# A change to a kernel

A Trainium2 kernel in Tile. Each change is traced through the code before it is run; then its result is given, and at the end why.

## The inputs

From the reference program:

~~~python
D_MODEL = 1024
BATCH = 1
SEQ = 512
DEPTH = 1
CHUNK = 64
Q_BLOCK = 128
CONV_DIM = D_MODEL // 2
CONV_WIDTH = 3
N_HEADS = 8
NOPE_DIM = 64
ROPE_DIM = 32
V_DIM = 64
Q_LORA = 384
KV_LORA = 256
ROPE_THETA = 10000.0
D_FF = 2816
PLE_DIM = 256
EPS = 1e-6
QK_DIM = NOPE_DIM + ROPE_DIM
SPLIT_SIZES = (CONV_DIM, CONV_DIM, CONV_DIM, Q_LORA, KV_LORA, ROPE_DIM, D_MODEL, D_MODEL)
N_IN = CONV_DIM * 3 + Q_LORA + KV_LORA + ROPE_DIM + 2 * D_MODEL
DEPTH_2 = 2
N_MIXERS = 3
EXPAND = 2
D_INNER = EXPAND * D_MODEL
GLA_HEADS = 4
GLA_DK = D_MODEL // GLA_HEADS
GLA_DV = D_INNER // GLA_HEADS
GLA_RANK = 16
GLA_GATE_NORM = 16.0
GLA_CHUNK = 64
DSA_HEADS = 16
DSA_HEAD_DIM = D_INNER // DSA_HEADS
IDX_HEADS = 8
IDX_DIM = 64
TOPK_MAX = 256
ATTN_SCALE = DSA_HEAD_DIM ** -0.5
INDEX_SCALE = (IDX_HEADS ** -0.5) * (IDX_DIM ** -0.5)
CONV_WIDTH_2 = 31
ROPE_THETA_2 = 500000.0
DSA_ROT_DIM = DSA_HEAD_DIM // 4
IDX_ROT_DIM = IDX_DIM // 4
ALPHA = (2 * DEPTH_2) ** 0.25
NORM_EPS = 1e-5
def setup_inputs(seed=0):
    out = dict(first_inputs(seed))
    for name, value in second_inputs(seed + 1).items():
        if name != "x":
            out[name + "_2"] = value
    return out
def setup_inputs(seed=0):
    import zlib
    import numpy as np
    out = dict(_drawn_inputs(seed))
    spreads = {}
    factors = {'g_q_lat': 8.0,
     'g_kv_lat': 7.359,
     'b_ffn_conv': 7.149,
     'gla_b_a_2': 7.194,
     'gla_gn_g_2': 8.0}
    for name, (base, spread) in spreads.items():
        noise = np.random.default_rng([zlib.crc32(name.encode()), seed]).standard_normal(out[name].shape)
        drawn = base * np.exp(spread * noise) if base else spread * noise
        out[name] = __import__('jax').numpy.asarray(drawn.astype(out[name].dtype))
    for name, factor in factors.items():
        out[name] = (out[name] * factor).astype(out[name].dtype)
    return out
~~~

## The kernel

This version passes the check below. Parts that the changes do not touch are left out, as marked.

~~~python
from contextlib import ExitStack, contextmanager
import numpy as np
import concourse.bass as bass
import concourse.tile as tile
from concourse import mybir
F32 = mybir.dt.float32
F32R = mybir.dt.float32r
I32 = mybir.dt.int32
BF16 = mybir.dt.bfloat16
U32 = mybir.dt.uint32
AF = mybir.ActivationFunctionType
OP = mybir.AluOpType
AX = mybir.AxisListType
S = 512
D = 1024
NB = 4
DC = D // 128
D_FF = 2816
FC = D_FF // 128
EPS = 1e-6
LN_EPS = 1e-5
ALPHA = 4.0 ** 0.25
QK_SCALE = 96.0 ** -0.5
ATTN_SCALE = 128.0 ** -0.5
INDEX_SCALE = (8 ** -0.5) * (64 ** -0.5)
TOPK = 128
# ... lines 27 to 32 stand in the diff
ORDER = mybir.DependencyInfo(mybir.DependencyClass.NoSync, mybir.DependencyReason.DATA)
ORDERED = "ordered"
WBUFS = 8
TMP = 6
VEC = {}
_n = 0
for _name, _w in (("g_mix_pre", 8), ("conv_a", 12), ("g_q_lat", 3), ("g_kv_lat", 2), ("g_mix_post", 8),
# ... lines 40 to 51 left out
def con_array():
    c = np.zeros((128, NCON), np.float32)
    p = np.arange(128)
# ... lines 55 to 57 left out
    dec = np.concatenate([f, k > m, k <= m], axis=1) / 16.0
    c[:, CON["decay"]:CON["decay"] + 384] = dec
    f32 = np.float32
    inv1 = f32(1) / (f32(10000.0) ** (np.arange(16, dtype=f32) * f32(2.0 / 32)))
    inv2 = f32(500000.0) ** (-np.arange(0, 32, 2, dtype=f32) / f32(32))
    inv3 = f32(500000.0) ** (-np.arange(0, 16, 2, dtype=f32) / f32(16))
    inv = np.zeros((128, 2), f32)
# ... lines 65 to 71 stand in the diff
    inv[0:32, 1], off[0:32, 1] = i2, 0.25
    inv[32:64, 1] = i2 * sgn
    inv[64:80, 1], off[64:80, 1] = np.concatenate([inv3, inv3]), 0.25
    inv[96:112, 1] = np.concatenate([-inv3, inv3])
    c[:, CON["inv"]:CON["inv"] + 2] = inv
    c[:, CON["off"]:CON["off"] + 2] = off
    c[:, CON["offpi"]:CON["offpi"] + 2] = np.where(off > 0, f32(np.pi / 2), f32(0))
# ... lines 79 to 81 left out
def program(tc, a, out, upto=99):
    nc = tc.nc
    top = ExitStack()
    wp = top.enter_context(tc.tile_pool(name="wp", bufs=4, reuse_waits="tile"))
    cp = top.enter_context(tc.tile_pool(name="cp", bufs=1, reuse_waits="tile"))
    sp = top.enter_context(tc.tile_pool(name="sp", bufs=2, reuse_waits="tile"))
    pp = top.enter_context(tc.tile_pool(name="pp", bufs=1, space=bass.MemoryType.PSUM))
    pe = nc.tensor
    class Engine:
        def __init__(self, eng):
            self.eng, self.last = eng, None
        def __getattr__(self, name):
            f = getattr(self.eng, name)
            def call(*args, **kw):
                r = f(*args, **kw).ins
                if ORDERED in self.state:
                    if self.last is not None:
                        tc.add_manual_dep(r, self.last.name, ORDER, reason="order of the program")
                    self.last = r
# ... lines 101 to 106 stand in the diff
        Engine.state.add(ORDERED)
        yield
        Engine.state.clear()
    top.enter_context(tc.manual_schedule(engines={mybir.EngineType.PE}))
    BUFS = {"mm": 3, "s": 2, "t": 2, "o": 1}
    def bank(tag):
        return pp.tile([128, S], F32, name="ps_" + tag, tag=tag, bufs=BUFS[tag])
    def tmp(name, dt=F32):
        return sp.tile([128, S], dt, name=name, tag="tmp", bufs=TMP)
    def f32v(x):
        return x.bitcast(F32)
    def copy(o_, i_, scale=1.0):
        act.activation(o_, i_, AF.Copy, scale=scale)
    def sub(o_, x, y):
        dve.tensor_tensor(o_, x, y, op=OP.subtract)
    def mul(o_, x, y):
        dve.tensor_tensor(o_, x, y, op=OP.mult)
    def add(o_, x, y):
        dve.tensor_tensor(o_, x, y, op=OP.add)
    def split(hi, lo, src, g=None):
        if g is None:
            copy(hi, src)
            sub(lo, src, f32v(hi))
        else:
            copy(hi, src, scale=g)
            dve.scalar_tensor_tensor(lo, src, g, f32v(hi), op0=OP.mult, op1=OP.subtract)
    class Slab:
        def __init__(self, ap, cols):
            self.cols, self.parts = cols, []
            self.step = 512 if cols % 384 else 384
            self.raw = wp.tile([128, 1024], F32, name="raw", tag="raw", bufs=4)
            with tc.high_priority(offset=AHEAD):
                nc.sync.dma_start(self.raw[:, :cols], ap)
        def split(self, n=2):
            for _ in range(min(n, -(-self.cols // self.step) - len(self.parts))):
                with tc.high_priority(offset=AHEAD):
                    self.part()()
            return self
        def part(self):
            c = len(self.parts) * self.step
            n = min(self.step, self.cols - c)
            hi = wp.tile([128, 512], F32R, name="whi", tag="whi", bufs=WBUFS)
            lo = wp.tile([128, 512], F32R, name="wlo", tag="wlo", bufs=WBUFS)
            self.parts.append((hi, lo))
            copy(hi[:, :n], self.raw[:, c:c + n])
            return lambda: sub(lo[:, :n], self.raw[:, c:c + n], f32v(hi[:, :n]))
        def __call__(self, c, m):
            i, o = c // self.step, c % self.step
            assert o + m <= self.step
# ... lines 156 to 161 stand in the diff
        for k in range(k0, n if k1 is None else k1):
            hi, lo = w(off + m * k, m)
            rh, rl = (t_[:, cs] for t_ in xs[k])
            three = [(hi, rh), (hi, rl), (lo, rh)]
            if lo_first:
                three = three[2:] + three[:2]
            for i, (l_, r_) in enumerate(three):
                pe.matmul(ps[:m, cs], l_, r_, start=(k == 0 and i == 0), stop=(k == n - 1 and i == 2))
    def proj(w, off, xs, m=128, tag="mm", cs=FULL):
        ps = bank(tag)
        part(ps, w, off, xs, m, cs=cs)
        return ps[:, cs]
    def proj_abreast(tiles, xs, tags=("mm", "mm", "mm")):
        pss = [bank(tag) for tag, _ in zip(tags, tiles)]
        for k in range(len(xs)):
            for ps, (w, off, m) in zip(pss, tiles):
                part(ps, w, off, xs, m, k, k + 1)
        return pss
    def mm3(ps, terms, i0=0, i1=None):
        n = len(terms)
        for i, ((lh, ll), (rh, rl)) in list(enumerate(terms))[i0:i1]:
# ... lines 183 to 185 left out
    class Stream:
        def __init__(self, steps=()):
            self.steps = list(steps)
        def run(self, n=1):
            for _ in range(min(n, len(self.steps))):
                self.steps.pop(0)()
        def drain(self):
            self.run(len(self.steps))
    drp = top.enter_context(tc.tile_pool(name="drp", bufs=1, space=bass.MemoryType.DRAM))
# ... lines 195 to 203 left out
    copy(cp.tile([128, 1], F32, name="warm"), ones)
# ... lines 205 to 209 left out
    X = cp.tile([128, DC, S], F32, name="X")
    XH = cp.tile([128, DC, S], F32R, name="XH")
    XL = cp.tile([128, DC, S], F32R, name="XL")
    xs = [(XH[:, c, :], XL[:, c, :]) for c in range(DC)]
    class Acc:
        def __init__(self, name):
            self.t = sp.tile([128, S], F32, name="acc_" + name, tag="acc", bufs=2)
            self.begun = set()
        def begin(self, cs):
            new = not self.begun & {cs.start, "all"}
            self.begun.add("all" if cs == FULL else cs.start)
            return new
        def add(self, src, cs=FULL):
            if self.begin(cs):
                dve.tensor_copy(self.t[:, cs], src)
            else:
                add(self.t[:, cs], self.t[:, cs], src)
        def square(self, src, cs=FULL):
            if self.begin(cs):
                act.activation(self.t[:, cs], src, AF.Square)
                return lambda: None
            q = tmp("sq")[:, cs]
            act.activation(q, src, AF.Square)
            return lambda: add(self.t[:, cs], self.t[:, cs], q)
        def add_square(self, src, cs=FULL):
            self.square(src, cs)()
        def total(self, ps, c, blocks=range(NB)):
            for i, b in enumerate(blocks):
                pe.matmul(ps[:, c + i:c + i + 1], self.t[:, b * 128:(b + 1) * 128], ones, start=True, stop=True)
    def small(name, w=NB):
        return sp.tile([128, w], F32, name=name, tag=name, bufs=2)
    def rsqrt(v, name, w=NB):
        y = small(name, w)
        t = small(name + "_t", w)
        steps = [lambda: dve.tensor_scalar(y.bitcast(I32), v.bitcast(I32), -0.5, float(0x5F3759DF), op0=OP.mult,
                                           op1=OP.add)]
        steps += [lambda: dve.scalar_tensor_tensor(t, y, -0.5, v, op0=OP.mult, op1=OP.mult),
                  lambda: mul(t, t, y),
                  lambda: dve.scalar_tensor_tensor(y, t, 1.5, y, op0=OP.add, op1=OP.mult)] * 3
        return y, steps
    def rms(acc, n, eps, name, blocks=range(NB), tag="t", steps=None):
        w = len(blocks)
        ps = bank(tag)
# ... lines 253 to 255 left out
        more = [lambda: dve.tensor_scalar(v, ps[:, 0:w], 1.0 / n, eps, op0=OP.mult, op1=OP.add)] + more
        if steps is None:
            run(more)
        else:
            steps += more
        return y
    def run(steps):
        for f in steps:
            f()
    def spread(*rs):
        ps = bank("t")
        cols = [r[:, b:b + 1] for r in rs for b in range(r.shape[1])]
        for b, r in enumerate(cols):
            pe.matmul(ps[:, b * 128:(b + 1) * 128], r.to_broadcast([128, 128]), ident, start=True, stop=True)
        return ps
    def seam(tail, stats, norm, fills, ws, xs_, m0=128, before=0, chain=0, ahead=1):
        blocks = (range(0, NB // 2), range(NB // 2, NB))
        for t_ in tail:
            t_(HALVES[0])
        for t_ in tail[:ahead]:
            t_(HALVES[1])
        steps = []
        r = stats(blocks[0], steps)
        run(steps)
        for t_ in tail[ahead:]:
            t_(HALVES[1])
        for n in range(2):
            for w in ws[:3 - n]:
                w.split(1)
        late_parts = {3: ws[2], 6: ws[3], 7: ws[3]}
        run(fills[:before])
        ps_ = spread(*r)
        fills = fills[before:]
        kb = round(9.5 + chain - 4 / 3 * len(fills))
        pss = [bank(tag) for tag in ("s", "s", "mm", "mm")]
        steps = []
        def some(n=1):
            run(steps[:n])
            del steps[:n]
        def chunks(cs, ps_, after):
            late = []
            for c in range(DC):
# ... lines 298 to 301 left out
                run(late)
                some()
                late = then + after(c)
            run(late)
# ... lines 306 to 309 left out
        def after_a(c):
# ... lines 311 to 313 left out
            if c == 1:
                r = stats(blocks[1], steps)
            return (late_parts[c].part(),) if c in late_parts else ()
        with ordered():
            chunks(HALVES[0], ps_, after_a)
            some(len(steps))
# ... lines 320 to 326 left out
    def pt_view(t_, t):
        v = t_[:, t * 128:(t + 1) * 128]
        return bass.AP(tensor=v.tensor, offset=v.offset, ap=[v.ap[0], [384, t + 1], [1, 128]])
    def pt_tiles(pool, bufs, w=1664):
        hi = pool.tile([128, w], F32R, name="pthi", tag="pthi", bufs=bufs)
        lo = pool.tile([128, w], F32R, name="ptlo", tag="ptlo", bufs=bufs)
        for t_ in (hi, lo):
            nc.gpsimd.memset(t_[:, 1408:1536].bitcast(F32), 0.0)
        return hi, lo
    def pt_terms(pt, j):
        c0 = min(j, 2) * 128
        return c0, tuple(t_[:, j * 384 + c0:j * 384 + S] for t_ in pt)
    def weighted(ps, m, vs, pt):
        for i, (a_, b_) in enumerate(((0, 0), (1, 0), (0, 1))):
# ... lines 341 to 350 stand in the diff
        for j in range(t + 1):
            pe.transpose(ps[:, j * 128:(j + 1) * 128], p_[:, j * 128:(j + 1) * 128], ident)
        pv = ps[:, :n].rearrange("p (j c) -> p j c", c=128)
        hi, lo = pt_view(pt[0], t), pt_view(pt[1], t)
        copy(hi, pv)
        sub(lo, pv, f32v(hi))
    def angles(dst, pos, i):
        ang, n_ = tmp("ang"), tmp("turn")
        magic = 12582912.0
        dve.tensor_scalar(ang, pos, ccol("inv", i), None, op0=OP.mult)
        dve.tensor_scalar(n_, ang, float(np.float32(1 / (2 * np.pi))), ccol("off", i), op0=OP.mult, op1=OP.add)
        dve.tensor_scalar(n_, n_, magic, None, op0=OP.add)
        dve.tensor_scalar(n_, n_, magic, None, op0=OP.subtract)
        for c in COS_STEPS:
            dve.scalar_tensor_tensor(ang, n_, -c, ang, op0=OP.mult, op1=OP.add)
        dve.tensor_scalar(ang, ang, ccol("offpi", i), 3.1415925, op0=OP.add, op1=OP.min)
        dve.tensor_scalar(ang, ang, -3.1415925, None, op0=OP.max)
        act.activation(dst, ang, AF.Sin)
    class Emb:
        def __init__(self, name, pt_ap, w_ap):
            self.name, self.pt_ap, self.w_ap = name, pt_ap, w_ap
            self.E, self.away = None, {}
        def load(self, pool, tags=None):
            self.x = []
            for k in range(2):
                pr = tmp("pr")
                nc.sync.dma_start(pr, self.pt_ap[:, k * S:(k + 1) * S])
                names = [f"{self.name}{p}{k}" for p in "hl"]
                h_, l_ = (pool.tile([128, S], F32R, name=n, tag=t, bufs=b) for n, (t, b) in
                          zip(names, tags or [(n, 1) for n in names]))
                split(h_, l_, pr)
                self.x.append((h_, l_))
        def hold(self, pool):
            self.E = pool.tile([128, DC, S], F32, name="E" + self.name, bufs=1)
            for i, d in self.away.items():
                nc.sync.dma_start(self.E[:, i, :], d)
        def steps(self, *tiles):
            ws = {j: slab(self.w_ap[j // 2][:, j % 2 * 512:j % 2 * 512 + 512], 512)
                  for j in sorted({i // 2 for i in tiles})}
            return [lambda i=i: self.tile(i, ws[i // 2]) for i in tiles]
        def step(self, *tiles):
            run(self.steps(*tiles))
        def tile(self, i, w):
            ps = proj(w, (i % 2) * 256, self.x)
            if self.E is None:
                t_ = tmp("eaway")
                copy(t_, ps)
                self.away[i] = drp.tile([128, S], F32, name=f"{self.name}d{i}", bufs=1)
                nc.sync.dma_start(self.away[i], t_)
            else:
                copy(self.E[:, i, :], ps)
    def pool(stack, name, side=None, bufs=1):
        return stack.enter_context(tc.tile_pool(name=name, bufs=bufs, reuse_waits="tile", side=side))
# ... lines 404 to 410 left out
    att = ExitStack()
    ap_ = pool(att, "att")
    xin, w_in = a["xT"], a["w_in"]
    w_first = []
    for c0, c1 in ((0, 1), (1, 2), (2, 4), (4, 6), (6, 8)):
        with tc.high_priority(offset=AHEAD):
            nc.sync.dma_start(X[:, c0:c1, :], xin[:, c0 * S:c1 * S].rearrange("p (a b) -> p a b", b=S))
        w = slab(a["w_lat"][:, c0 * 384:c1 * 384], (c1 - c0) * 384)
        for i in range(c0, c1):
            split(XH[:, i, :], XL[:, i, :], X[:, i, :], vcol("g_mix_pre", i))
            w_first.append(lambda c, m, w=w, k=i - c0: w(k * 384 + c, m))
    acc = Acc("x")
    for c in range(DC):
        acc.add_square(X[:, c, :])
    QNH = ap_.tile([128, 3, S], F32R, name="QNH")
    QNL = ap_.tile([128, 3, S], F32R, name="QNL")
    KVH = ap_.tile([128, 2, S], F32R, name="KVH")
    KVL = ap_.tile([128, 2, S], F32R, name="KVL")
    accq, acck = Acc("q"), Acc("kv")
    for i, ps in enumerate(proj_abreast([(lambda c, m, i=i: w_first[c // 128](128 * i, m), 0, 128)
                                         for i in range(3)], xs)):
        split(QNH[:, i, :], QNL[:, i, :], ps, vcol("g_q_lat", i))
        accq.add_square(ps)
    for i in range(2):
        ps = proj(slab(w_in[i], 1024), 0, xs, tag="s")
# ... lines 436 to 442 stand in the diff
    def latent(acc_, n, name):
        ps_ = bank("t")
        acc_.total(ps_, 0)
        v = small(name + "_v")
        dve.scalar_tensor_tensor(v, ps_[:, 0:NB], 1.0 / n, r_u2, op0=OP.mult, op1=OP.mult)
        dve.tensor_scalar(v, v, EPS, None, op0=OP.add)
        r, steps = rsqrt(v, name)
        run(steps)
# ... lines 451 to 457 stand in the diff
    srq = small("srq")
    nsrq = small("nsrq")
    rq = latent(accq, 384, "rq")
    dve.tensor_scalar(srq, rq, QK_SCALE, None, op0=OP.mult)
    dve.tensor_scalar(nsrq, rq, -QK_SCALE, None, op0=OP.mult)
    rk = latent(acck, 256, "rk")
    posi, pos1 = tmp("posi", I32), tmp("pos1")
    nc.scalar.dma_start(posi, a["pos1"].to_broadcast([128, S]))
# ... lines 466 to 496 stand in the diff
            if k0 == 0:
                st["ps"] = bank("mm")
                st["w"] = slab(w_in[3 + 3 * c], 1024)
            part(st["ps"], st["w"], 0, xs, 128, k0, k1)
            if k1 == DC:
                st["ac"] = tmp("ac")
                copy(st["ac"], st["ps"])
        def x_half(k0, k1):
            if k0 == 0:
                st["ps"] = bank("mm")
                st["w"] = slab(w_in[4 + 3 * c], 1024)
            part(st["ps"], st["w"], 0, xs, 128, k0, k1)
            if k1 == DC:
                mul(st["ac"], st["ps"], st["ac"])
        def b_half(k0, k1):
            if k0 == 0:
                st["ps"] = bank("mm")
                st["w"] = slab(w_in[5 + 3 * c], 1024)
# ... lines 515 to 527 stand in the diff
    fill.run(4)
# ... lines 529 to 543 stand in the diff
    def mla_k(p):
        ps_ = proj(slab(a["w_kv_k"][:, p * 256:(p + 1) * 256], 256), 0, kvn)
        kf = tmp("kf")
        mul(kf, ps_, rkb)
# ... lines 548 to 560 stand in the diff
            MX[h] = [small(n_ + str(h % 2)) for n_ in ("mx", "nb", "sm")]
        mx, nb, sm = (x[:, t:t + 1] for x in MX[h])
        bl = slice(t * 128, (t + 1) * 128)
        n = max(256, (t + 1) * 128)
# ... lines 565 to 592 stand in the diff
        for t in (0, 1):
            soft_t(PR[h, t], t, pt)
# ... lines 595 to 602 stand in the diff
        if h < 7:
            mla_s(h + 1, 2)
# ... lines 605 to 610 stand in the diff
    my_ = pool(ph, "mixy")
    mxs = ExitStack()
    mx_ = pool(mxs, "mix")
    CH = mx_.tile([128, 4, S], F32R, name="CH")
    CL = mx_.tile([128, 4, S], F32R, name="CL")
    M1 = my_.tile([128, DC, S], F32, name="M1")
    MH = mx_.tile([128, DC, S], F32R, name="MH")
    ML = mx_.tile([128, DC, S], F32R, name="ML")
    for c in range(4):
        split(CH[:, c, :], CL[:, c, :], CV[c])
    ca = [(CH[:, c, :], CL[:, c, :]) for c in range(4)]
    ob = [(OBH[:, c, :], OBL[:, c, :]) for c in range(4)]
    phe = ExitStack()
    emb1.load(pool(phe, "plex", "right"))
    for half, (name, src) in enumerate((("w_a_out", ca), ("w_b_out", ob))):
        for i in range(DC):
            ps = proj(slab(w_in[15 + 8 * half + i], 1024), 0, xs)
            g = tmp("gate")
            mul(g, ps, rub)
            act.activation(g, g, AF.Sigmoid)
            if i % 2 == 0:
                wo = slab(a[name][i // 2], 1024)
            ps = proj(wo, (i % 2) * 512, src)
            if half == 0:
                mul(M1[:, i, :], ps, g)
            else:
                mul(g, ps, g)
                add(g, g, M1[:, i, :])
                split(MH[:, i, :], ML[:, i, :], g)
    ms = [(MH[:, c, :], ML[:, c, :]) for c in range(DC)]
    for c in range(DC):
        nc.sync.dma_start(X[:, c, :], xin[:, c * S:(c + 1) * S])
    def post_norm(tail, y, acc_, gname, pre, fills, ws, xs_, m0=128):
        nacc = Acc("n") if pre else None
        sums = []
        def norm(c, cs, ps_):
            t_ = tmp("pn")[:, cs]
            x_, h_, l_ = (b_[:, c, cs] for b_ in (X, XH, XL))
            g_ = vcol(pre, c) if pre else None
            def first():
                dve.scalar_tensor_tensor(t_, y[:, c, cs], vcol(gname, c), ps_[:, HALVES[0]], op0=OP.mult, op1=OP.mult)
            def second():
                add(x_, x_, t_)
                copy(h_, x_, 1.0 if g_ is None else g_)
                if pre:
                    sums.append(nacc.square(x_, cs))
            def last():
                if g_ is None:
                    sub(l_, x_, f32v(h_))
                else:
                    dve.scalar_tensor_tensor(l_, x_, g_, f32v(h_), op0=OP.mult, op1=OP.subtract)
                if pre:
                    sums.pop(0)()
            return (first, second), (last,)
        pss = seam(tail, lambda bs, steps: [rms(acc_, D, EPS, "rp", bs, "o", steps)], norm, fills, ws, xs_, m0)
        return pss, nacc
    def rows(w_ap, i0, i1, xs_, pss=(), tags=()):
        for i, ps_ in enumerate(pss):
            yield i, ps_
        for n, i in enumerate(range(i0 + len(pss), i1)):
            yield i, proj(slab(w_ap[i], 1024), 0, xs_, tag=tags[n] if n < len(tags) else "mm")
    def tail_of(w_ap, tiles, xs_, drain, cols=1024):
        ws = [slab(w_ap[i], cols) for i in tiles]
        return [lambda cs, i=i, w=w: drain(i, proj(w, 0, xs_, cs=cs), cs) for i, w in zip(tiles, ws)]
# ... lines 675 to 679 left out
    def drain_o(i, ps, cs=FULL):
        acc.add_square(ps, cs)
        copy(Y[:, i, cs], ps)
    pss = proj_abreast([(slab(a["w_o"][i], 1024), 0, 128) for i in range(3)], ms)
    for i, ps in rows(a["w_o"], 0, DC - LAST, ms, pss, ("s", "s")):
# ... lines 685 to 688 left out
    fills = emb1.steps(*FILLS[0])
    pss, acc = post_norm(tail, Y, acc, "g_mix_post", "g_ffn_pre", fills, first_of(a["w_ffn_up"]), xs)
    ph.close()
    def finish():
        for c in range(DC):
            nc.sync.dma_start(out[:, c * S:(c + 1) * S], X[:, c, :])
# ... lines 695 to 702 left out
    def conv_f(i, ps_):
        s_ = fp.tile([128, S], F32, name="up", tag="up", bufs=2)
        mul(s_, ps_, RU)
        t_ = tmp("upt")
        act.activation(t_, s_, AF.Identity, bias=vcol("b_ffn", i), scale=vcol("conv_ffn", 88 + i))
        dve.scalar_tensor_tensor(t_[:, 1:], s_[:, :S - 1], vcol("conv_ffn", 44 + i), t_[:, 1:],
                                 op0=OP.mult, op1=OP.add)
        dve.scalar_tensor_tensor(t_[:, 2:], s_[:, :S - 2], vcol("conv_ffn", i), t_[:, 2:],
                                 op0=OP.mult, op1=OP.add)
        return t_
    fs, gts = {}, {}
    ups = rows(a["w_ffn_up"], 0, 2 * FC, xs, pss, ("mm", "o"))
    first = [next(ups) for _ in range(len(pss))]
    r = rms(acc, D, EPS, "rf")
    first.append(next(ups))
    copy(RU, spread(r))
    first.append(next(ups))
    def f_tile(k):
        if k >= FC:
            return
        for j in range(2):
            i, ps_ = first.pop(0) if first else next(ups)
# ... lines 725 to 728 left out
        mul(t_, t_, gt)
        fs[k] = tuple(fp.tile([128, S], F32R, name="f" + n_, tag="f" + n_, bufs=9) for n_ in "hl")
        split(fs[k][0], fs[k][1], t_)
# ... lines 732 to 734 left out
    for gi, (k0, k1) in enumerate(groups):
# ... lines 736 to 741 left out
        def drain_f(i, ps, cs=FULL):
            if gi == 0:
                copy(Y[:, i, cs], ps)
            else:
                add(Y[:, i, cs], ps, Y[:, i, cs])
                if last:
                    nacc.add_square(Y[:, i, cs], cs)
        pss = proj_abreast([(slab(wd[i], n), 0, 128) for i in range(3)], fx)
        for i in range(DC - LAST if last else DC):
            drain_f(i, pss[i] if i < 3 else proj(slab(wd[i], n), 0, fx, tag="s" if i < 5 else "mm"))
# ... lines 752 to 754 left out
    fills = emb1.steps(6, 7) + emb2.steps(0, 1, 2)
    pss, _ = post_norm(tail, Y, nacc, "g_ffn_post", None, fills, first_of(a["w_ple_gate"]), xs)
# ... lines 757 to 762 left out
    def drain_e(i, ps, cs=FULL):
        g = tmp("pg")[:, cs]
        act.activation(g, ps, AF.Sigmoid)
        mul(E_[:, i, cs], E_[:, i, cs], g)
        nacc.add_square(E_[:, i, cs], cs)
    for i, ps in rows(a["w_ple_gate"], 0, DC - LAST, xs, pss):
        drain_e(i, ps)
    tail = tail_of(a["w_ple_gate"], range(DC - LAST, DC), xs, drain_e)
    fills = emb2.steps(*FILLS[2])
    ws = [Slab(a["gla_a"], 768)] + [Slab(a["gla_qk"][j], 1024) for j in range(3)]
    pss, _ = post_norm(tail, E_, nacc, "g_ple_post", None, fills, ws, xs, 96)
# ... lines 774 to 777 left out
    def ln_ple(layer, tail, s1, s2, emb, last, fills):
        E_ = emb.E
        def stats(bs, steps):
            ps_ = bank("o")
# ... lines 782 to 794 left out
        def norm(c, cs, ps_):
            x_, h_, l_ = (b_[:, c, cs] for b_ in (X, XH, XL))
# ... lines 797 to 805 left out
        for i, ps_ in rows(w_ap, 0, DC, xs, pss):
# ... lines 807 to 823 left out
    def w_out_add(ps_, grp, i, sums=None, cs=FULL):
        x_ = X[:, i, cs]
# ... lines 826 to 863 left out
    nc.gpsimd.iota(jp, pattern=[[1, 128]], base=0, channel_multiplier=-1, allow_small_or_imprecise_dtypes=True)
# ... lines 865 to 867 left out
        t_ = gq.tile([128, 128], F32, name=f"diag{i}")
        nc.gpsimd.memset(t_, 0.0)
        dg.append(t_)
    GH, GL, EX, VS, ZS, PTS, TS, QKS, GACC, VW = ({} for _ in range(10))
# ... lines 872 to 875 left out
        ps_ = bank("s")
# ... lines 877 to 880 left out
        act.activation(e_, e_, AF.Exp, scale=-1.0)
# ... lines 882 to 886 left out
        copy(QKS[h, j], ps_, scale=1.0 / 16 if j < 2 else 1.0)
    def gla_qk(h, j):
        gla_qk_keep(h, j, proj(slab(a["gla_qk"][4 * h + j], 1024), 0, xs))
    def gla_exp(h, c, b):
        if (c, b) == (0, 0):
            EX[h] = []
        if b == 0:
            EX[h].append((gq.tile([128, 4, S], F32, name="ex", tag="ex", bufs=2),
                          gq.tile([128, 3, 128], F32, name="far", tag="far", bufs=2)))
        ex, far = EX[h][c]
        ps_ = bank("s")
        for i, g_ in enumerate((GH[h], GL[h])):
            pe.matmul(ps_[:, :384], g_[:, b, c * 128:(c + 1) * 128], dech, start=(i == 0), stop=(i == 1))
        bl = slice(b * 128, (b + 1) * 128)
# ... lines 901 to 916 left out
    def gla_v(h, b, between=lambda: None):
# ... lines 918 to 921 left out
        ps_ = bank("mm")
        bl = slice(b * 128, (b + 1) * 128)
# ... lines 924 to 931 left out
        ps_ = proj(slab(a["gla_z"][4 * h + i], 1024), 0, xs)
        act.activation(ZS[h][:, i, :], ps_, AF.Silu)
    def gla_scores(h, j):
        if j == 0:
            PTS[h] = pt_tiles(gp if h < 3 else gpt, 1, 4 * S)
        pt = PTS[h]
        ps_ = bank("ttso"[j])
        bj = slice(j * 128, (j + 1) * 128)
        for i in range(j, NB):
            bi = slice(i * 128, (i + 1) * 128)
            for c in range(2):
                ex, far = EX[h][c]
                if i == j:
                    l_, r_ = ex[:, 0, bj], ex[:, 3, bi]
                else:
                    l_ = ex[:, 1, bj]
                    r_ = ex[:, 2, bi] if i == j + 1 else far[:, {(0, 2): 0, (0, 3): 1, (1, 3): 2}[j, i], :]
# ... lines 949 to 953 left out
        if j < NB - 1:
            c0 = (j + 1) * 128
# ... lines 956 to 958 left out
        ps_ = bank("o" if vc % 2 else "s")
# ... lines 960 to 989 left out
    for h in range(4):
# ... lines 991 to 1027 left out
        else:
# ... lines 1029 to 1043 left out
            begun, steps = w_out_begin("gla_w_out", TS[h])
# ... lines 1045 to 1077 left out
    swm = [(i + 16) % 32 for i in range(32)]
    def rope_idx(ps_):
        t_, u_ = tmp("ixr"), tmp("ixu")
# ... lines 1081 to 1085 left out
    def rope_head(ps_, hi, lo):
        t_, u_ = tmp("hr"), tmp("hu")[0:32, :]
# ... lines 1088 to 1094 left out
    VH = dp.tile([128, NB, 128], F32R, name="dvh")
    VL = dp.tile([128, NB, 128], F32R, name="dvl")
    WI = ip.tile([128, NB, 8], F32, name="WI")
# ... lines 1098 to 1100 left out
    QS, ZD, QR = {}, {}, {}
# ... lines 1102 to 1106 left out
    def dsa_z_halves(h):
        st = {}
        def first():
# ... lines 1110 to 1115 left out
    def dsa_q(h):
        qh = dp.tile([128, S], F32R, name="dqh", tag="dqh", bufs=2)
        ql = dp.tile([128, S], F32R, name="dql", tag="dql", bufs=2)
# ... lines 1119 to 1122 left out
    QR[0] = pss[1], pss[2]
# ... lines 1124 to 1127 left out
        ps_ = bank("sots"[b])
# ... lines 1129 to 1132 left out
    def idx_stack(h, r_):
# ... lines 1134 to 1136 left out
        sub(st[b0:b0 + 64, :], r_[a0:a0 + 64, :], f32v(st[a0:a0 + 64, :]))
        return st
    def idx_head(h, st):
        for t in range(1, NB):
            n = 128 * (t + 1)
            ps_ = bank("st"[(h + t) % 2])
            bl = slice(t * 128, (t + 1) * 128)
            pe.matmul(ps_[:, :n], st[:, bl], KIH[:, :n], start=True, stop=False)
            pe.matmul(ps_[:, :n], st[:, bl], KIL[:, :n], start=False, stop=True)
            w_ = WI[:, t, h:h + 1]
            rl = tmp("rl")
            act.activation(rl[:, :n], ps_[:, :n], AF.Relu)
            if h == 0:
                dve.tensor_scalar(SC[t], rl[:, :n], w_, None, op0=OP.mult)
            else:
                dve.scalar_tensor_tensor(SC[t], rl[:, :n], w_, SC[t], op0=OP.mult, op1=OP.add)
    r01 = rope_idx(pss[1])
    r23 = rope_idx(pss[2])
    for b in range(NB):
# ... lines 1156 to 1158 left out
    for h in range(8):
        if h in (0, 2):
            qi[2 + h // 2] = rope_idx(proj(slab(dw[3 + h // 2], 1024), 0, xs))
        elif h == 4:
            rope_head(proj(slab(dw[5], 1024), 0, xs), KH, KL)
        elif h == 6:
            z0 = proj(slab(dw[7], 1024), 0, xs)
# ... lines 1166 to 1174 left out
    nc.gpsimd.affine_select(out=MK[0], in_=MK[0], pattern=[[-1, 128]], compare_op=OP.is_ge, fill=NEG, base=0,
                            channel_multiplier=1)
    cur, wk = {}, {}
    for t in range(1, NB):
        n = 128 * (t + 1)
        nc.gpsimd.affine_select(out=SC[t][:, n - 128:n], in_=SC[t][:, n - 128:n], pattern=[[-1, 128]],
                                compare_op=OP.is_ge, fill=FILL, base=0, channel_multiplier=1)
        cur[t] = SC[t]
        wk[t] = ip.tile([128, n], F32, name=f"wk{t}")
    def topk_round(t):
        m8 = ip.tile([128, 8], F32, name="m8", tag="m8", bufs=4)
# ... lines 1186 to 1191 left out
    for n, z in enumerate(zs):
        upto_ = (n + 1) * ROUNDS // len(zs)
        for r in range(done, upto_):
            for t in range(1, NB):
# ... lines 1196 to 1203 left out
    for t in range(1, NB):
        dve.tensor_tensor(MK[t], cur[t], SC[t], op=OP.is_equal)
        dve.tensor_scalar(MK[t], MK[t], NEG, None, op0=OP.mult)
    ix.close()
    tp = pool(ph, "dst", "right")
    HG = 4
    def dsa_s(h, t):
        qh, ql = QS[h]
        if t == 0:
            MX[h] = [small(n_ + str(h % 2)) for n_ in ("mx", "nb", "sm")]
        mx, nb, sm = (x[:, t:t + 1] for x in MX[h])
        bl = slice(t * 128, (t + 1) * 128)
        n = max(256, (t + 1) * 128)
        ps_ = bank("s")
        mm3(ps_[:, :n], [((qh[:, bl], ql[:, bl]), (KH[:, :n], KL[:, :n]))])
        n = (t + 1) * 128
        p_ = PR[h, t] = tp.tile([128, n], F32, name=f"dp{t}", tag=f"dp{t}")
        dve.tensor_tensor_reduce(p_, ps_[:, :n], MK[t], 1.0, FILL, OP.add, OP.max, mx)
        dve.tensor_scalar(nb, mx, -ATTN_SCALE, None, op0=OP.mult)
        soft_exp(p_, p_, ATTN_SCALE, nb, sm)
    def dsa_av(h, pt):
        ps_ = bank("o")
        weighted(ps_, 128, [(VH[:, j, :], VL[:, j, :]) for j in range(NB)], pt)
        mul(ZD[h], ps_, ZD[h])
    def dsa_t():
        return tuple(tp.tile([128, S], F32R, name=n_, tag=n_, bufs=HG) for n_ in ("dth", "dtl"))
    def parts_of(j):
        t_ = dsa_t()
        split(*t_, ZD[j])
        return t_
    PR, MX = {}, {}
    for t in range(NB):
# ... lines 1236 to 1239 left out
    fill = Stream()
    rest = Stream(sum((dsa_z_halves(h) for h in range(13, 16)), []))
    for h in range(16):
        pt = pt_tiles(tp, 1)
        for t in (0, 1):
            soft_t(PR[h, t], t, pt)
# ... lines 1246 to 1250 left out
        else:
            fill.run(1)
        for t in (2, 3):
            soft_t(PR[h, t], t, pt)
# ... lines 1255 to 1257 left out
        fill.run(2)
        if h < HG:
            rest.run((2, 2, 1, 1)[h])
        if h == 15:
            emb3.load(dp, [("dqh", 2), ("dql", 2)])
            ts = [parts_of(j) for j in range(12, 15)] + [dsa_t()]
            begun, steps = w_out_begin("dsa_w_out", ts)
            steps[0]()
        dsa_av(h, pt)
        if h == 15:
            split(*ts[3], ZD[15])
            steps[1]()
        elif h % HG == HG - 1:
            fill.drain()
            ts = [parts_of(j) for j in range(h - HG + 1, h + 1)]
            fill = Stream(lambda i=i, g=h // HG, ts=ts: w_out("dsa_w_out", g, i, ts) for i in range(DC))
# ... lines 1274 to 1278 left out
    ln_ple(1, tail, sums[0], sums[1], emb3, True, emb3.steps(*FILLS[4]))
# ... lines 1280 to 1301 left out
def layout(i):
    o = {}
    i = {k: np.asarray(v) for k, v in i.items()}
    feat = lambda x: np.ascontiguousarray(x.T.reshape(-1, 128, S).transpose(1, 0, 2).reshape(128, -1))
    o["xT"] = feat(i["x"][0])
    o["pT"] = feat(i["p"][0, 0])
    o["p2T"] = np.stack([feat(i["p_2"][j, 0]) for j in range(2)])
# ... lines 1309 to 1328 stand in the diff
    o["w_kv_v"] = _moving(np.ascontiguousarray(kv[:, :, 64:]).reshape(256, 512))[0]
    o["w_a_out"] = _pairs(i["w_a_out"][0], 2)
    o["w_b_out"] = _pairs(i["w_b_out"][0], 2)
    o["w_o"] = _tiles(i["w_o"][0])
    fo = np.concatenate([np.concatenate([128 * k + np.arange(128), D_FF + 128 * k + np.arange(128)])
                         for k in range(FC)])
# ... lines 1335 to 1339 left out
    qk = np.concatenate([np.concatenate([256 * h + np.arange(256), 1024 + 256 * h + np.arange(256)])
# ... lines 1341 to 1356 left out
    order = [np.arange(o5, o6), np.arange(o5, o6), np.arange(o4, o5), np.arange(o1, o2)]
    for h in range(16):
        order += [128 * h + np.arange(128), o3 + 128 * h + np.arange(128)]
    o["dsa_w"] = _tiles(d[:, np.concatenate(order)])
# ... lines 1361 to 1371 left out
        "gn_g": _cols(i["gla_gn_g_2"][0]), "ln_g": _cols(i["ln_g_2"]), "ln_b": _cols(i["ln_b_2"]),
    }
    o["vec"] = np.ascontiguousarray(np.concatenate([v[n] for n in VEC], axis=1))
    o["con"] = con_array()
    return o
def kernel(**inputs):
# ... lines 1378 to 1384 stand in the diff
    with tile.TileContext(nc) as tc:
        program(tc, aps, o)
    r = run_bass_kernel_spmd(nc, [arrays], core_ids=[0])
    got = np.asarray(r.results[0]["out_0"])
    return np.ascontiguousarray(got.reshape(128, DC, S).transpose(2, 1, 0).reshape(1, S, D))
~~~

## The check

Each version is built for the chip and then run in the instruction-level simulator with its race detector on. The run must end, and the outputs must be finite and agree with the reference within bounds. A version can fail by a data race, a semaphore race, a deadlock, NaN or inf, wrong values, a read of memory that it has not written, or a refusal by the build. The simulator fills memory that was never written with NaN and refuses most reads of bytes that still belong to an earlier tile. Tile gives a tile its slot at its first write; tiles of one tag take their slots in the order in which the code first writes them, while other ready work may be reordered; a deadlock over slots is found when the kernel is built. The race detector takes semaphore waits and drains, with what follows from them, as order. Queue order serves between TensorE's matmuls and transposes, except in the row-tile case below; on another engine it does not order a compute instruction's write after an earlier compute instruction's read, whatever the distance. It also counts as data races, when nothing orders them, two engines on one PSUM bank and 32-partition quadrant, reads included; two matmuls from different row tiles of one tiling mode into one bank and quadrant; and two Pool instructions in which different Q7 cores both read or both write the same 16 partitions, the cores being counted from each operand's start partition. A wait on an engine's compute instruction covers its earlier compute instructions. Most reads of SBUF or PSUM bytes last written under another tensor's name are refused, padding included.

## Change 1, to the kernel above

~~~diff
--- before.py
+++ after.py
@@ -27,6 +27,7 @@
 NEG = -1.0e30
 FILL = -3.0e38
 FULL = slice(0, S)
+FULL_P = slice(0, 128)
 HALVES = (slice(0, S // 2), slice(S // 2, S))
 TAKEN = -3.3e38
 AHEAD = 40
@@ -65,7 +66,7 @@
     off = np.zeros((128, 2), f32)
     sgn = np.concatenate([-np.ones(16), np.ones(16)]).astype(f32)
     i1 = np.concatenate([inv1, inv1])
-    for base, is_cos in ((0, False), (32, True), (64, True), (96, False)):
+    for base, is_cos in ((0, True), (32, True), (64, False), (96, False)):
         inv[base:base + 32, 0] = i1 if is_cos else i1 * sgn
         off[base:base + 32, 0] = 0.25 if is_cos else 0.0
     i2 = np.concatenate([inv2, inv2])
@@ -101,6 +102,7 @@
             return call
     Engine.state = set()
     act, dve = Engine(nc.scalar), Engine(nc.vector)
+    gps = nc.gpsimd
     @contextmanager
     def ordered():
         act.last = dve.last = None
@@ -156,6 +158,26 @@
             return tuple(t_[:, o:o + m] for t_ in self.parts[i])
     def slab(ap, cols):
         return Slab(ap, cols).split()
+    class Folded:
+        def __init__(self, ap):
+            self.tiles = []
+            raw = wp.tile([128, 1024], F32, name="raw", tag="raw", bufs=4)
+            with tc.high_priority(offset=AHEAD):
+                nc.sync.dma_start(raw, ap)
+                for i in range(2):
+                    t_ = wp.tile([128, 512], F32R, name="whi", tag="whi", bufs=WBUFS)
+                    v, r = (x.rearrange("p (k c) -> p k c", c=128) for x in (t_[:, :], raw[:, i * 512:(i + 1) * 512]))
+                    copy(v[:, :, 0:64], r[:, :, 0:64])
+                    sub(v[:, :, 64:128], r[:, :, 64:128], f32v(v[:, :, 0:64]))
+                    self.tiles.append(t_)
+        def proj(self, xs, tag="mm"):
+            ps = bank(tag)
+            for k, (h_, l_) in enumerate(xs):
+                w = self.tiles[k // 4][:, k % 4 * 128:k % 4 * 128 + 128]
+                two = [(ps, w, h_), (ps[0:64, :], w[:, 0:64], l_)]
+                for i, (o_, w_, x_) in enumerate(two if k < len(xs) - 1 else two[::-1]):
+                    pe.matmul(o_, w_, x_, start=(k == 0 and i == 0), stop=(k == len(xs) - 1 and i == 1))
+            return ps
     lo_first = False
     def part(ps, w, off, xs, m=128, k0=0, k1=None, cs=FULL):
         n = len(xs)
@@ -341,10 +363,10 @@
             for j in range(NB):
                 c0, r = pt_terms(pt, j)
                 pe.matmul(ps[:m, c0:], vs[j][a_], r[b_], start=(j == 0 and i == 0), stop=(j == NB - 1 and i == 2))
-    def soft_exp(p_, src, scale, nb, sm):
+    def soft_exp(p_, src, scale, nb, sm, eng=dve):
         act.activation(p_, src, AF.Exp, bias=nb, scale=scale, accum_out=sm)
         dve.reciprocal(sm, sm)
-        dve.tensor_scalar(p_, p_, sm, None, op0=OP.mult)
+        eng.tensor_scalar(p_, p_, sm, None, op0=OP.mult)
     def soft_t(p_, t, pt):
         n = (t + 1) * 128
         ps = bank("t")
@@ -436,7 +458,7 @@
         split(KVH[:, i, :], KVL[:, i, :], ps, vcol("g_kv_lat", i))
         acck.add_square(ps)
     r_u = rms(acc, D, EPS, "ru")
-    rub, rkb, TE, TO = (X[:, c, :] for c in range(4))
+    rub, rkb, COS, SIN = (X[:, c, :] for c in range(4))
     CV = [X[:, 4 + c, :] for c in range(4)]
     r_u2 = small("ru2")
     mul(r_u2, r_u, r_u)
@@ -451,7 +473,7 @@
         o_ = small(name + "_r")
         mul(o_, r, r_u)
         return o_
-    kr = proj(slab(w_in[2], 1024), 0, xs)
+    kr = Folded(w_in[2]).proj(xs)
     copy(rub, spread(r_u))
     rub2 = ap_.tile([128, S], F32, name="rub2")
     mul(rub2, rub, rub)
@@ -466,31 +488,43 @@
     dve.tensor_copy(pos1, posi)
     T1 = tmp("T1")
     angles(T1, pos1, 0)
-    dve.memset(TE[0:64, :], 1.0)
-    dve.memset(TO[64:128, :], 1.0)
-    copy(TE[64:128, :], T1[64:128, :])
-    copy(TO[0:64, :], T1[0:64, :])
+    for r in (slice(0, 64), slice(64, 128)):
+        gps.dma_start(COS[r, :], T1[0:64, :])
+        gps.dma_start(SIN[r, :], T1[64:128, :])
+    swm = [(i + 16) % 32 for i in range(32)]
+    def rope(src, r):
+        t_, u_ = tmp("rot"), tmp("swapped")
+        dve.stream_shuffle(u_[r, :], src[r, :], swm)
+        mul(t_[r, :], src[r, :], COS[r, :])
+        mul(u_[r, :], u_[r, :], SIN[r, :])
+        add(t_[r, :], t_[r, :], u_[r, :])
+        return t_
     KT, QT = ([tuple(ap_.tile([128, S], F32R, name=f"{n}{p}{par}") for p in "hl") for par in range(2)]
               for n in "KQ")
-    kpe, kps = tmp("kpe"), tmp("kps")
-    for par, tab in ((0, TE), (1, TO)):
-        r0, s0 = (32, 0) if par else (64, 96)
-        r, sw = slice(r0, r0 + 32), slice(s0, s0 + 32)
-        mul(kps[r, :], kr[sw, :], tab[sw, :])
-        mul(kpe[r, :], kr[r, :], tab[r, :])
-        add(kpe[r, :], kpe[r, :], kps[r, :])
-        mul(kpe[r, :], kpe[r, :], rub[r, :])
-        h_, l_ = KT[par]
-        copy(h_[r, :], kpe[r, :])
-        sub(l_[r, :], kpe[r, :], f32v(h_[r, :]))
-        copy(h_[sw, :], kpe[r, :])
-        sub(l_[sw, :], kpe[r, :], f32v(h_[r, :]))
-    mkq = ap_.tile([1, 128], BF16, name="mkq")
-    mkk = ap_.tile([1, 128], BF16, name="mkk")
-    dve.memset(mkq, 0.0)
-    dve.memset(mkq[:, 0:64], 1.0)
-    dve.memset(mkk, 0.0)
-    dve.memset(mkk[:, 64:128], NEG)
+    NOPE = slice(0, 64), slice(64, 128)
+    ROPE = slice(64, 96), slice(32, 64)
+    MASK = slice(96, 128), slice(0, 32)
+    for tiles, value, first in ((QT, 1.0, 0), (KT, NEG, 64)):
+        m_ = tmp("mask")[0:32, :]
+        gps.memset(m_, value)
+        gps.affine_select(out=m_, in_=m_, pattern=[[1, S]], compare_op=OP.is_ge, fill=0.0, base=-first,
+                          channel_multiplier=-128)
+        gps.affine_select(out=m_, in_=m_, pattern=[[-1, S]], compare_op=OP.is_ge, fill=0.0, base=first + 63,
+                          channel_multiplier=128)
+        for (h_, l_), r in zip(tiles, MASK):
+            gps.tensor_copy(h_[r, :], m_)
+            gps.memset(l_[r, :].bitcast(F32), 0.0)
+    krl, krs = tmp("krl"), tmp("krs")
+    r = slice(0, 64)
+    copy(krl[r, :], kr[64:128, :])
+    add(krs[r, :], kr[r, :], krl[r, :])
+    kpe = rope(krs, r)
+    r = ROPE[1]
+    mul(kpe[r, :], kpe[r, :], rub[r, :])
+    copy(KT[1][0][r, :], kpe[r, :])
+    copy(KT[0][0][ROPE[0], :], kpe[r, :])
+    for par in (1, 0):
+        sub(KT[par][1][ROPE[par], :], kpe[r, :], f32v(KT[1][0][r, :]))
     def conv_a(c):
         st = {}
         def c_half(k0, k1):
@@ -515,13 +549,13 @@
             part(st["ps"], st["w"], 0, xs, 128, k0, k1)
             if k1 == DC:
                 ac, t_ = st["ac"], CV[c]
-                mul(ac, ac, rub2)
+                gps.tensor_tensor(ac, ac, rub2, op=OP.mult)
                 copy(t_, ac, scale=vcol("conv_a", 8 + c))
                 dve.scalar_tensor_tensor(t_[:, 1:], ac[:, :S - 1], vcol("conv_a", 4 + c), t_[:, 1:],
                                          op0=OP.mult, op1=OP.add)
                 dve.scalar_tensor_tensor(t_[:, 2:], ac[:, :S - 2], vcol("conv_a", c), t_[:, 2:],
                                          op0=OP.mult, op1=OP.add)
-                mul(t_, t_, rub)
+                gps.tensor_tensor(t_, t_, rub, op=OP.mult)
                 mul(t_, st["ps"], t_)
         return [lambda f=f, k=k: f(k, k + 4) for f in (c_half, x_half, b_half) for k in (0, 4)]
     fill = Stream(sum((conv_a(c) for c in range(4)), []))
@@ -529,15 +563,14 @@
     copy(rkb, spread(rk))
     qn = [(QNH[:, i, :], QNL[:, i, :]) for i in range(3)]
     kvn = [(KVH[:, i, :], KVL[:, i, :]) for i in range(2)]
-    VH = ap_.tile([128, NB, 512], F32R, name="VH")
-    VL = ap_.tile([128, NB, 512], F32R, name="VL")
+    V = ap_.tile([128, NB, 8, 128], F32R, name="V")
     wv = slab(a["w_kv_v"], 1024)
     for b in range(NB):
         ps = bank("s" if b % 2 else "mm")
         bl = slice(b * 128, (b + 1) * 128)
         mm3(ps, [((kvn[k][0][:, bl], kvn[k][1][:, bl]),
                   wv(k * 512, 512)) for k in range(2)])
-        split(VH[:, b, :], VL[:, b, :], ps, rk[:, b:b + 1])
+        split(V[:, b, :, 0:64], V[:, b, :, 64:128], ps[:, :].rearrange("p (h c) -> p h c", c=64), rk[:, b:b + 1])
     OBH = m1.tile([128, 4, S], F32R, name="OBH")
     OBL = m1.tile([128, 4, S], F32R, name="OBL")
     WQ, PR, MX = {}, {}, {}
@@ -548,13 +581,21 @@
         for par in range(2):
             r = slice(64 * par, 64 * par + 64)
             split(KT[par][0][r, :], KT[par][1][r, :], kf[r, :])
-    def mla_q(h):
-        if h % 2 == 0:
-            WQ[0] = slab(a["w_q_up"][h // 2], 768)
-        ps_ = proj(WQ[0], (h % 2) * 384, qn)
-        qf = tmp("qf")
-        mul(qf, ps_, TO if h % 2 else TE)
-        split(QT[h % 2][0], QT[h % 2][1], qf)
+    QR = []
+    WQ[0] = slab(a["w_q_up"][0], 768)
+    def mla_r(j):
+        h_, l_ = (ap_.tile([128, S], F32R, name=f"qr{p}{j}") for p in "hl")
+        split(h_, l_, rope(proj(WQ[0], j * 384, qn), FULL_P))
+        QR.append((h_, l_))
+    def mla_q(p):
+        if p % 2 == 0:
+            WQ[1] = slab(a["w_q_up"][1 + p // 2], 768)
+        ps_ = proj(WQ[1], (p % 2) * 384, qn)
+        for par in range(2):
+            h = 2 * p + par
+            for t_, src in zip(QT[par], QR[h // 4]):
+                gps.dma_start(t_[ROPE[par], :], src[h % 4 * 32:h % 4 * 32 + 32, :])
+            split(QT[par][0][NOPE[par], :], QT[par][1][NOPE[par], :], ps_[NOPE[par], :])
     def mla_s(h, t):
         (qh, ql), (kh, kl) = QT[h % 2], KT[h % 2]
         if t == 0:
@@ -565,28 +606,32 @@
         ps_ = bank("s")
         pe.matmul(ps_[:, :n], qh[:, bl], kh[:, :n], start=True, stop=False)
         pe.matmul(ps_[:, :n], qh[:, bl], kl[:, :n], start=False, stop=False)
-        pe.matmul(ps_[:, :n], ql[:, bl], kh[:, :n], start=False, stop=False)
-        pe.matmul(ps_[:, bl], mkq, mkk, start=False, stop=True)
+        pe.matmul(ps_[:, :n], ql[:, bl], kh[:, :n], start=False, stop=True)
         n = (t + 1) * 128
         dve.tensor_reduce(mx, ps_[:, :n], AX.X, OP.max)
         mul(nb, mx, nsrq[:, t:t + 1])
         p_ = PR[h, t] = ap_.tile([128, n], F32, name=f"p{t}", tag=f"p{t}")
-        soft_exp(p_, ps_[:, :n], srq[:, t:t + 1], nb, sm)
+        soft_exp(p_, ps_[:, :n], srq[:, t:t + 1], nb, sm, gps)
     def mla_av(h, pt):
         ps_ = bank("o")
         par, p = h % 2, h // 2
-        m = 64 * (par + 1)
-        weighted(ps_, m, [(VH[:, j, p * 128:p * 128 + m], VL[:, j, p * 128:p * 128 + m]) for j in range(NB)], pt)
-        o = slice(64 * par, 64 * par + 64)
-        split(OBH[o, p, :], OBL[o, p, :], ps_[o, :])
+        steps = [(0, 128, j) for j in range(NB - 1)] + [(1, 64, j) for j in range(NB)] + [(0, 128, NB - 1)]
+        for n, (i, m, j) in enumerate(steps):
+            c0, r_ = pt_terms(pt, j)
+            pe.matmul(ps_[:m, c0:], V[:, j, h, 0:m], r_[i], start=(n == 0), stop=(n == len(steps) - 1))
+        o, other = NOPE[par], NOPE[1 - par]
+        t_, u_ = tmp("ot"), tmp("ou")
+        copy(u_[o, :], ps_[other, :])
+        add(t_[o, :], ps_[o, :], u_[o, :])
+        split(OBH[o, p, :], OBL[o, p, :], t_[o, :])
+    mla_r(0)
     mla_k(0)
     mla_q(0)
-    mla_q(1)
     fill.run(1)
     for t in range(NB):
         mla_s(0, t)
         if t == 1:
-            fill.run(1)
+            mla_r(1)
     fill.run(1)
     for h in range(8):
         pt = pt_tiles(ap_, 1)
@@ -595,8 +640,6 @@
         if h < 7:
             mla_s(h + 1, 0)
             mla_s(h + 1, 1)
-        if h < 6:
-            mla_q(h + 2)
         fill.run(1)
         for t in (2, 3):
             soft_t(PR[h, t], t, pt)
@@ -605,6 +648,7 @@
             mla_s(h + 1, 3)
         if h < 6 and h % 2 == 0:
             mla_k(h // 2 + 1)
+            mla_q(h // 2 + 1)
         fill.run(1 if h < 7 else 99)
         mla_av(h, pt)
     att.close()
@@ -1309,20 +1353,16 @@
     o["pos1"] = np.ascontiguousarray(i["positions"])
     o["pos2"] = np.ascontiguousarray(i["positions_2"])
     r32 = np.arange(32)
-    sw = (r32 + 16) % 32
     w = i["w_in"][0]
     kr = 2176
     o["w_lat"] = np.ascontiguousarray(
         w[:, 1536:1920].reshape(8, 128, 384).transpose(1, 0, 2).reshape(128, -1))
-    order = [np.arange(1920, 2176), kr + sw, kr + r32, kr + r32, kr + sw]
+    order = [np.arange(1920, 2176), kr + r32, kr + r32, kr + r32, kr + r32]
     for c in range(4):
         order += [base + 128 * c + np.arange(128) for base in (512, 1024, 0)]
     order += [np.arange(2208, 4256)]
     o["w_in"] = _tiles(w[:, np.concatenate(order)])
-    qo = []
-    for h in range(8):
-        n, r, s = 96 * h + np.arange(64), 96 * h + 64 + r32, 96 * h + 64 + sw
-        qo += [s, r, n] if h % 2 else [n, r, s]
+    qo = [96 * h + 64 + r32 for h in range(8)] + [96 * h + np.arange(64) for h in range(8)]
     o["w_q_up"] = _pairs(i["w_q_up"][0][:, np.concatenate(qo)], 2)
     kv = i["w_kv_up"][0].reshape(256, 8, 128)
     o["w_kv_k"] = _pairs(np.ascontiguousarray(kv[:, :, :64]).reshape(256, 512), 4)[0]
@@ -1378,7 +1418,7 @@
     import concourse.bacc as bacc
     from concourse.bass_utils import run_bass_kernel_spmd
     arrays = {f"in_{k}": v for k, v in layout(inputs).items()}
-    nc = bacc.Bacc("TRN2", target_bir_lowering=False, num_devices=1)
+    nc = bacc.Bacc("TRN2", target_bir_lowering=False, num_devices=1, dynamic_dma_scratch_size=8192)
     aps = {k[3:]: nc.dram_tensor(k, v.shape, mybir.dt.from_np(v.dtype), kind="ExternalInput").ap()
            for k, v in arrays.items()}
     o = nc.dram_tensor("out_0", (128, DC * S), F32, kind="ExternalOutput").ap()
~~~

### Trace

1. Hunks in order.
 - `FULL_P` is added. `con_array` makes rows 0:64 of column 0 cosine and rows 64:128 signed sine. `gps = nc.gpsimd`.
 - `Folded`: one "raw" slot, two "whi" slots, one PSUM bank of tag "mm".
 - `soft_exp` gains `eng`. TE/TO become COS/SIN (X[:, 2], X[:, 3]), filled by Pool-queue DMAs. `rope` takes two "tmp" slots.
 - Mask rows go into QT/KT through `gps.memset`, `affine_select` and `tensor_copy`; the mkq/mkk matmul goes.
 - Two conv multiplies move to Pool. VH/VL become `V` [128,4,8,128].
 - `mla_r` adds four [128,512] tiles. `mla_q` handles a head pair. `mla_av` folds hi and lo.
 - `layout` reorders columns. The DMA scratch becomes 8192.

2. Tables. T1[0:64] is cosine and T1[64:128] is sine with signs -,+ per 32 rows. Both are copied to both 64-row halves. `swm` swaps 16-row halves within 32, so row i<16 gives x_i cos - x_{i+16} sin. This matches the rotation that the old swapped weight columns gave.

3. `Folded`. Tile 2 of w_in now holds four equal 32-column groups, so columns 64:128 repeat 0:64 and `r[:, :, 64:128] - hi` is the residue. k=0 starts with the full 128-row matmul and `start=True`. Middle k adds hi·l into rows 0:64. At k=7 the order is reversed and the full matmul stops the group. Rows 0:64 hold hi·(h+l), and rows 64:128 hold lo·h. `copy(krl[r, :], kr[64:128, :])` and `add` sum them, using one PSUM input per Vector instruction. The add waits on krl, so the ACT and DVE reads of that bank are ordered.

4. Key rope. `kpe[32:64]` is scaled by rub and copied to KT[1] rows 32:64 and KT[0] rows 64:96. Both subtractions take inputs starting at partition 32, so their two SBUF inputs share a quadrant.

5. Does the mask keep its meaning? For `first=0` the selects keep 128p <= i <= 128p+63; for `first=64`, 128p+64 <= i <= 128p+127. At p=0, Q is 1 on 0..63 and K is NEG on 64..127; at p=3, on 384..447 and 448..511. From p=4 both are zero. The product over rows is NEG only for first-half queries against second-half keys of the same block, as the removed matmul had it. Row coverage: parity 0 is 0:64, 64:96, 96:128; parity 1 is 64:128, 32:64, 0:32. No row of QT or KT stays unwritten.

6. Queries. `qo` gives two rope tiles, then four nope tiles, so WQ[0] is the rope pair and `1 + p // 2` is 1,1,2,2. `mla_q(0)` and `mla_q(1)` read QR[0]; `mla_q(2)`, at h=2, reads QR[1], made by `mla_r(1)` during the first scores. The DMAs write float32r, which the Trainium skill treats as a cast reserved for the GpSimd queue, and `gps.dma_start` is that queue. At h=0, `mla_q(1)` follows `mla_s(1, 3)`, so both parities of QT have had their last reads written. The last call, at h=4, is `mla_q(3)`.

7. Values. `V[..., 0:64]` is hi and 64:128 is lo per head. `mla_av` starts with (0,128,j=0), c0=0, covering the bank; it ends with (0,128,j=3), c0=256. Rows 0:64 collect hi·pthi and hi·ptlo, and rows 64:128 collect lo·pthi. For odd h, `u_[64:128]` takes ps[0:64] and is added to ps[64:128]. The values come out right.

8. Slots. While WQ[0] is held (2 parts), the key slab takes 1, WQ[1] takes 2 and a conv slab takes 2: 7 of 8 "whi". In "tmp", `u_` is written before `t_` in both new places, and each is read soon after. No wait cycle appears. V costs 16 KiB as VH and VL did; QR adds 8 KiB and the scratch reduction frees 8 KiB if the builder's default is the 16 KiB carveout; the total cannot be formed from the printed lines.

9. Pool operands. The printed older Pool instructions start at partition 0. Now `gps.tensor_copy(h_[r, :], m_)` and `gps.memset(l_[r, :]...)` have r = 96:128. Counted from the operand's start, cores 0 and 1 write partitions 96..111 and 112..127. A full-height Pool instruction writes those with cores 6 and 7. Is there always a wait between the two kinds?

10. Full-height `gps` work nearby includes the following.
 - `soft_exp(..., gps)`: its input follows ACT's exp, which follows PE matmuls reading QT and KT, which wait on the mask writes. Ordered.
 - `gps.tensor_tensor(ac, ac, rub2)` for c=0: it needs only x_half's DVE multiply and rub2, both independent of the masks.
 - `nc.gpsimd.memset(t_[:, 1408:1536].bitcast(F32), 0.0)` for h=0's pthi/ptlo: no input, and the tag's first slot has no earlier tile.

11. If the last two stay behind the first softmax multiply on Pool, that instruction's wait covers the masks. But they are ready while Pool idles awaiting the softmax, and ready work may be reordered. Hoisted after the masks, the memset has no data dependence on them. Hoisted before, the slot wait of `gps.memset(m_, value)` is on readers of an older tmp tile, which need not have waited for the pthi memset. The Trainium skill's GPSIMD page says that consecutive Pool instructions are no barrier between Q7 cores and that a wait on the producer's semaphore is needed. The bytes differ, so the pair has no data dependence. The check's rule names the 16 partitions and includes two reads, so differing bytes do not close it.

12. Remaining places: `gps.tensor_scalar(p_, p_, sm, ...)` and the conv multiplies use SBUF only, legal for GpSimd. In `split(QT...)` the DVE subtraction follows ACT's copy through the hi rows.

13. Arithmetic, coverage and slots hold. The likely outstanding fault is that cores 0,1 and cores 6,7 both write partitions 96..127 with no wait where a full-height Pool instruction is moved up. The printed order alone would be covered by the softmax wait. The forecast is a data race, with passing the main alternative.

Verdict before the run: it fails with a data race (chance of passing: 42 in 100).

### Result

The version passed the check. It also gave the right result on a Trainium2 chip.

## Why change 1 passed

A near version was refused by the build:

~~~text
ValueError: Not enough space for pool "att" with 80 kb per partition, max_allocated=0 in MemoryType.SB. There was 75.9375 kb per partition left
  Pool allocated at kernel.py:424
  line 1426, in kernel: program(tc, aps, o)
  line 1326, in program: top.close()
~~~

From that version to this one:

~~~diff
--- before.py
+++ after.py
@@ -175,6 +175,7 @@
             for k, (h_, l_) in enumerate(xs):
                 w = self.tiles[k // 4][:, k % 4 * 128:k % 4 * 128 + 128]
-                pe.matmul(ps, w, h_, start=(k == 0), stop=False)
-                pe.matmul(ps[0:64, :], w[:, 0:64], l_, start=False, stop=(k == len(xs) - 1))
+                two = [(ps, w, h_), (ps[0:64, :], w[:, 0:64], l_)]
+                for i, (o_, w_, x_) in enumerate(two if k < len(xs) - 1 else two[::-1]):
+                    pe.matmul(o_, w_, x_, start=(k == 0 and i == 0), stop=(k == len(xs) - 1 and i == 1))
             return ps
     lo_first = False
@@ -615,9 +616,8 @@
         ps_ = bank("o")
         par, p = h % 2, h // 2
-        for i, m in ((0, 128), (1, 64)):
-            for j in range(NB):
-                c0, r_ = pt_terms(pt, j)
-                pe.matmul(ps_[:m, c0:], V[:, j, h, 0:m], r_[i], start=(i == 0 and j == 0),
-                          stop=(i == 1 and j == NB - 1))
+        steps = [(0, 128, j) for j in range(NB - 1)] + [(1, 64, j) for j in range(NB)] + [(0, 128, NB - 1)]
+        for n, (i, m, j) in enumerate(steps):
+            c0, r_ = pt_terms(pt, j)
+            pe.matmul(ps_[:m, c0:], V[:, j, h, 0:m], r_[i], start=(n == 0), stop=(n == len(steps) - 1))
         o, other = NOPE[par], NOPE[1 - par]
         t_, u_ = tmp("ot"), tmp("ou")
@@ -1419,5 +1419,5 @@
     from concourse.bass_utils import run_bass_kernel_spmd
     arrays = {f"in_{k}": v for k, v in layout(inputs).items()}
-    nc = bacc.Bacc("TRN2", target_bir_lowering=False, num_devices=1)
+    nc = bacc.Bacc("TRN2", target_bir_lowering=False, num_devices=1, dynamic_dma_scratch_size=8192)
     aps = {k[3:]: nc.dram_tensor(k, v.shape, mybir.dt.from_np(v.dtype), kind="ExternalInput").ap()
            for k, v in arrays.items()}
~~~

The easiest place to break was the space for pool "att". Per partition its tiles are: QN 12 KiB, KV 8, `rub2` 2, `KT` and `QT` 16, `V` 16, the four new `QR` tiles 8, `pthi` and `ptlo` 13, `p0` to `p3` 5. That is 80 KiB, the "80 kb" of the message.

The near version had 75.9375 kb left at that pool and was refused. Of the lines that differ, only `dynamic_dma_scratch_size=8192` changes the space; the matmul reorderings allocate nothing. The Trainium skill's SBUF page gives a 16 KiB descriptor scratch per partition; if that is the builder's default and 8192 counts bytes per partition, the line frees 8 KiB: about 83.9375 kb against 80, some 3.9 kb spare. That the build accepted the pool shows that at least the missing 4.0625 kb was freed. The deciding rule, that a pool must fit the space left, comes from the message.

`V` takes the 16 KiB that `VH` and `VL` took, so the growth is `QR`'s 8 KiB less the removed `mkq` and `mkk`: no more than the scratch gives back. The build accepted it, and the chip run shows the smaller scratch served these DMAs there.

The trace in hindsight. Step 11 went wrong, and step 13 with it, which took the supposed race for an outstanding fault: "ready work may be reordered" became a forecast. In the printed order `soft_exp(..., gps)` comes first. Its input follows exp, the score matmuls and so the mask rows in `QT` and `KT`, so its wait covers the mask writes. The conv multiply stands in `b_half`, whose second half is reached only at the `fill.run(1)` after the `mla_s(0, t)` loop, and the pt memsets come later still. The race detector found no such unordered pair in the schedule that was built; that schedule is not printed, and whether the scheduler could make the hoist is not shown. The hazard of two Q7 cores on one 16-partition group is real; what was assumed was that it arises here.

Step 8 named the right line and stopped early: "the total cannot be formed" holds for all of SBUF, but the pool's 80 KiB can be summed, and the growth can be set against the 8 KiB freed. The first was not done.

To carry over. When a change adds tiles and shrinks the DMA scratch together, sum the pool's growth in bytes against the bytes freed. Before forecasting a Pool race, check which instruction comes first in the schedule that was built, since ready work may be reordered, and what its wait already covers.
